# A change to a kernel

A Trainium2 kernel in raw Bass. Each change is traced through the code before it is run; then its result is given, and at the end why.

## The inputs

From the reference program:

~~~python
D_MODEL = 1024
BATCH = 1
SEQ = 256
DEPTH = 4
DEC_BATCH = 8
DEC_SEQ = 4
PAST_LEN = 256
PAGE_SIZE = 128
N_MIXERS = 3
N_A = (DEPTH + 2) // 3
N_B = (DEPTH + 1) // 3
N_C = DEPTH // 3
D_FF = 2816
NORM_EPS = 1e-6
RWKV_HEAD_DIM = 64
RWKV_HEADS = D_MODEL // RWKV_HEAD_DIM
RWKV_DECAY_LORA = 64
RWKV_AAA_LORA = 64
RWKV_MV_LORA = 32
RWKV_GATE_LORA = 160
RWKV_LNX_EPS = 64e-5
DIFF_HEADS = 8
DIFF_HEAD_DIM = 64
DIFF_E = 2 * DIFF_HEAD_DIM
DIFF_WIDTH = DIFF_HEADS * DIFF_E
SUBLN_EPS = 1e-5
Q_BLOCK = 128
REL_BUCKETS = 32
REL_MAX_EXACT = 16
REL_MAX_DIST = 128
GDN_HEADS = 8
GDN_DK = 128
GDN_DV = 128
GDN_CONV = 4
GDN_CHUNK = 64
GDN_QKV = GDN_HEADS * (2 * GDN_DK + GDN_DV)
GDN_IN = GDN_QKV + GDN_HEADS * GDN_DV + 2 * GDN_HEADS
kernel_name = 'hybrid_rwkv7_diffattn_gdn_macaron_step'
~~~

The reference program's inputs, by name, type and shape:

~~~text
x_prompt: float32 [1, 256, 1024]
x_sample: float32 [8, 4, 1024]
state_rwkv_wkv: float32 [2, 8, 16, 64, 64]
state_rwkv_shift: float32 [2, 8, 1024]
cache_attn_k: float32 [1, 20, 128, 8, 128]
cache_attn_v: float32 [1, 20, 128, 8, 128]
state_gdn: float32 [1, 8, 8, 128, 128]
state_gdn_conv: float32 [1, 8, 3, 3072]
page_table: int32 [8, 2]
norm_w: float32 [4, 3, 1024]
final_norm_w: float32 [1024]
ffn_w_gate: float32 [4, 2, 1024, 2816]
ffn_w_up: float32 [4, 2, 1024, 2816]
ffn_w_down: float32 [4, 2, 2816, 1024]
rwkv_mu: float32 [2, 6, 1024]
rwkv_w_rkv: float32 [2, 3, 1024, 1024]
rwkv_w_o: float32 [2, 1024, 1024]
rwkv_w0: float32 [2, 1024]
rwkv_w1: float32 [2, 1024, 64]
rwkv_w2: float32 [2, 64, 1024]
rwkv_a0: float32 [2, 1024]
rwkv_a1: float32 [2, 1024, 64]
rwkv_a2: float32 [2, 64, 1024]
rwkv_g1: float32 [2, 1024, 160]
rwkv_g2: float32 [2, 160, 1024]
rwkv_k_k: float32 [2, 1024]
rwkv_k_a: float32 [2, 1024]
rwkv_r_k: float32 [2, 16, 64]
rwkv_lnx_w: float32 [2, 1024]
rwkv_lnx_b: float32 [2, 1024]
rwkv_v0: float32 [1, 1024]
rwkv_v1: float32 [1, 1024, 32]
rwkv_v2: float32 [1, 32, 1024]
attn_w_qkv: float32 [1, 1024, 3072]
attn_w_o: float32 [1, 1024, 1024]
attn_lambda: float32 [1, 4, 64]
attn_subln_w: float32 [1, 128]
rel_bias: float32 [32, 8]
gdn_w_in: float32 [1, 1024, 4112]
gdn_conv_w: float32 [1, 4, 3072]
gdn_a_log: float32 [1, 8]
gdn_dt_bias: float32 [1, 8]
gdn_norm_w: float32 [1, 128]
gdn_w_o: float32 [1, 1024, 1024]
~~~

## The kernel

This version passes the check below. Parts that the changes do not touch are left out, as marked.

~~~python
import math
import numpy as np
import concourse.bass as bass
from concourse import mybir
from contextlib import ExitStack
D = 1024
SEQ = 256
DEC_B, DEC_T = 8, 4
NS = DEC_B * DEC_T
NT = SEQ + NS
CH = D // 128
DFF = 2816
# ... lines 13 to 15 left out
SLOTS = 4
# ... lines 17 to 21 left out
TOK_TILES = [(0, 128), (128, 128), (256, NS)]
RH = 16
DE = 64
RC = 64
NCHUNK = SEQ // RC
LADDER = 6
GH = 8
GROUP = 4
LEVELS = 7
def constant_table():
    m = np.arange(128)[:, None]
    n = np.arange(128)[None, :]
    parts, at = {}, 0
    cols = []
    def put(name, a):
        nonlocal at
        a = np.asarray(a, np.float32)
        full = np.zeros((128, a.shape[1]), np.float32)
        full[:a.shape[0]] = a
        cols.append(full)
        parts[name] = (at, at + a.shape[1])
        at += a.shape[1]
# ... lines 44 to 46 left out
    m64, n64 = m % RC, np.arange(RC)[None, :]
# ... lines 48 to 50 left out
    for i in range(1, LADDER):
        b = 2 ** i
        put(f"block{i}", (m64 // b == n64 // b + 1) & (m64 // b % 2 == 1))
    put("strict4", ((n > m) & (m // DEC_T == n // DEC_T))[:NS, :NS])
    put("incl4", ((n >= m) & (m // DEC_T == n // DEC_T))[:NS, :NS])
# ... lines 56 to 61 stand in the diff
    put("reset", np.broadcast_to(reset, (128, NT)))
    put("strict128", n > m)
    put("incl128", n >= m)
    put("after128", n < m)
# ... lines 66 to 84 left out
def attention_constants():
    parts, cols, at = {}, [], 0
    def put(name, a):
        nonlocal at
        full = np.zeros((128, a.shape[1]), np.float32)
        full[:a.shape[0]] = a
        cols.append(full)
        parts[name] = (at, at + a.shape[1])
        at += a.shape[1]
# ... lines 94 to 105 left out
    for r in range(4):
        own = (2 * r + row // 64)[:, None] == (np.arange(NS) // DEC_T)[None, :]
# ... lines 108 to 113 left out
def program(nc, t, stages):
# ... lines 115 to 119 left out
    with ctx:
        def sb(name, shape, dt=f32):
            return ctx.enter_context(nc.sbuf_tensor(name, shape, dt))
        def sem(name):
            return ctx.enter_context(nc.semaphore(name))
        x = sb("x", [128, CH, NT])
        h = sb("h", [128, CH, NT])
        ring = sb("ring", [128, SLOTS, 4096])
        work_at = nc.sbuf_base
        work = sb("work", [128, 12, CH, NT])
# ... lines 130 to 145 left out
        def const(name, p=128, n=None):
            a, b = CONST_COLS[name]
            return consts[0:p, a:b if n is None else a + n]
        ident = const("ident")
# ... lines 150 to 152 left out
        bank = [ctx.enter_context(nc.psum_tensor(f"bank{i}", [128, 512], f32)) for i in range(8)]
# ... lines 154 to 161 left out
        half_done = sem("half_done")
# ... lines 163 to 179 left out
        def vec(ap2d, n):
            at = len(rows)
# ... lines 182 to 206 left out
        def lora_units(j):
            kq = "(k q) n -> q k n"
            first = [(0, 128, 8, 64, t["rwkv_w1"][j].rearrange(kq, q=128)),
# ... lines 210 to 246 left out
        def W(i):
            return work[:, i]
        def by_feature(at):
            return prm[:, at:at + CH].unsqueeze(2).broadcast_to([128, CH, NT])
        R_, K_, V_, SW_, XX_, GATE_, BONUS_, XM0_, XM1_, A_, SV_, LORA_ = range(12)
# ... lines 252 to 304 stand in the diff
        shift_transposed = sem("shift_transposed")
        last_cols_ready = sem("last_cols_ready")
# ... lines 307 to 309 left out
        v_stored = sem("v_stored")
# ... lines 311 to 317 left out
        kk_ssq = sem("kk_ssq")
        kk_rms = sem("kk_rms")
# ... lines 320 to 330 stand in the diff
        x_ready = sem("x_ready")
        y_raw = sem("y_raw")
        y_ready = sem("y_ready")
        xy_raw = sem("xy_raw")
        rhs_raw = sem("rhs_raw")
        rhs_ready = sem("rhs_ready")
# ... lines 337 to 350 stand in the diff
        mean_raw = sem("mean_raw")
        centered = sem("centered")
# ... lines 353 to 359 left out
        state_out_ready_dve = sem("state_out_ready_dve")
        prompt_state_stored = sem("prompt_state_stored")
        chunk_tok_raw = sem("chunk_tok_raw")
        chunk_tok_ready = sem("chunk_tok_ready")
        chunk_a_raw = sem("chunk_a_raw")
# ... lines 365 to 368 left out
        so_raw = sem("so_raw")
        st_new_raw = sem("st_new_raw")
# ... lines 371 to 376 left out
            def after(s_, n=1):
                seen[s_] = seen.get(s_, 0) + n
                eng.wait_ge(s_, seen[s_])
# ... lines 380 to 456 left out
        sdiff_ready = ue_ready
        so2_raw = sem("so2_raw")
# ... lines 459 to 464 stand in the diff
        chunk_u_ready = pageT_ready_act
# ... lines 466 to 553 left out
        at = 0
# ... lines 555 to 610 left out
        def _(pe):
# ... lines 612 to 660 left out
            def rwkv(s, j):
# ... lines 662 to 717 left out
                for c in range(CH):
                    after(kk_squared)
                    nc.tensor.matmul(bank[c][:, 0:NT], blk64, W(LORA_)[:, c, :], start=True, stop=True).then_inc(kk_ssq, 1)
                for c in range(CH):
                    after(rk_ready)
                    after(kk_rms)
                    nc.tensor.matmul(bank[c][:, 0:NT], blk64, W(BONUS_)[:, c, :], start=True, stop=True).then_inc(rk_sum, 1)
                after(mixed_ready)
                for c in range(NCHUNK):
                    chunk_matrices(c)
                    if c:
# ... lines 729 to 738 stand in the diff
                for c in range(CH):
# ... lines 740 to 766 stand in the diff
                    nc.tensor.matmul(bank[c][:, 0:NT], blk64, W(PI_)[:, c, :], start=True, stop=True).then_inc(var_raw, 1)
                after(sd_ready, 8)
                after(og_ready, 8)
                square(b + 8, W(O_), 0, lambda d: None)
            def ladder(tn, levels, NL, Xm, XT, Ym, x_half=0, between=lambda k: None):
                after(xt_start)
                for e in range(2):
                    for q in range(2):
                        last = nc.tensor.transpose(bank[(4, 7)[e]][0:tn, 128 * q:128 * q + tn], XT[0:tn, 2 * e + q, 0:tn],
                                                   ident[0:tn, 0:tn])
                    last.then_inc(x0_raw, 1)
                between(0)
                for l in range(1, levels):
                    after(nl_ready)
                    for e in range(2):
                        after(x_ready)
                        for q in range(2):
                            i = 2 * e + q
                            last = nc.tensor.matmul(bank[(4, 7)[e]][0:tn, 128 * q:128 * q + tn], NL[0:tn, (l - 1) % NL.shape[1], i, 0:tn],
                                                    Xm[0:tn, i, 0:tn], start=True, stop=True)
                        last.then_inc(y_raw, 1)
                    for e in range(2):
                        after(y_ready)
                        for q in range(2):
                            i = 2 * e + q
                            if l < levels - 1:
                                c = 256 * x_half + 128 * q
                                nc.tensor.matmul(bank[5 + e][0:tn, c:c + tn], XT[0:tn, i, 0:tn], Ym[0:tn, i, 0:tn],
                                                 start=True, stop=True)
                            c = 256 * (1 - x_half) + 128 * q
                            last = nc.tensor.matmul(bank[5 + e][0:tn, c:c + tn], Ym[0:tn, i, 0:tn],
                                                    XT[0:tn, i, 0:tn], start=True, stop=True)
                        last.then_inc(xy_raw, 1)
                    between(l)
                after(x_ready, 2)
# ... lines 802 to 885 left out
            def chunk_output(c, g):
# ... lines 887 to 890 left out
                for q in range(4):
                    hp = 4 * g + q
                    for i in range(3):
                        for r in HALVES:
                            nc.tensor.matmul(bank[OS_BANK[g]][r, 64 * q:64 * q + 64],
                                             (T64, RU, v)[i][r, hp, :],
                                             (W(RT_)[r, hp, t], a[r, hp, 0, 0:64], a[r, hp, 1, 0:64])[i],
                                             start=(i == 0), stop=(i == 2), skip_group_check=True)
                    for i in range(2):
                        for r in HALVES:
# ... lines 901 to 951 stand in the diff
                pe.wait_ge(h_ready, 8 * (s + 1))
# ... lines 953 to 963 left out
                for i, (t0, tn) in enumerate(TOK_TILES):
                    for w, (src, raw, ready) in enumerate(((1, ktok_raw, ktok_ready), (2, vtok_raw, vtok_ready))):
# ... lines 966 to 970 left out
                        last.then_inc(raw, 1)
# ... lines 972 to 1182 left out
            for s, (kind, n) in enumerate(stages):
# ... lines 1184 to 1194 left out
                if kind == "ffn":
# ... lines 1196 to 1199 left out
                    with pe.Fori(0, 2) as i:
                        for j in range(4):
                            half = j % 2
# ... lines 1203 to 1223 left out
        def _(act):
# ... lines 1225 to 1233 left out
            def high_part(u, e):
                raw, k = weight_piece(u, e)
# ... lines 1236 to 1238 left out
            def rwkv(s, j):
# ... lines 1240 to 1274 left out
                nc.scalar.activation(W(AT_), W(XX_), ACT.Exp).then_inc(p_prev_ready, 1)
                for c in range(NCHUNK):
                    for a in range(3):
                        after(chunk_tok_raw)
                        nc.scalar.copy(tok[c % 2][a][:, :, :].rearrange("p c n -> p (c n)"), bank[TOK_BANK[a]][:, :]).then_inc(chunk_tok_ready, 1)
# ... lines 1280 to 1282 left out
                    for l in range(LADDER - 1):
                        for g in range(2):
                            after(inv_raw)
                            nc.scalar.copy(both[:, 4 * g:4 * g + 4].rearrange("p c w n -> p (c w n)"), bank[X_BANK[g]][:, :]).then_inc(inv_ready, 1)
# ... lines 1287 to 1289 left out
                    for g in range(2):
                        after(inv_raw)
                        nc.scalar.copy(XTfin[:, 4 * g:4 * g + 4, :],
# ... lines 1293 to 1311 stand in the diff
                for c in range(CH):
# ... lines 1313 to 1318 stand in the diff
                    for e in range(2):
                        after(y_raw)
                        nc.scalar.copy(Ym[0:tn, 2 * e:2 * e + 2, 0:tn], pairs((4, 7)[e])[0:tn, 0, :, 0:tn]).then_inc(y_ready, 1)
                    between(l)
            def chunk_rhs(g):
                after(chunk_r_raw)
                nc.scalar.copy(RU[:, 4 * g:4 * g + 4, :].rearrange("p c n -> p (c n)"), bank[RU_BANK[g]][:, 0:256]).then_inc(chunk_r_ready, 1)
# ... lines 1326 to 1348 stand in the diff
                    for d in range(8):
                        act.wait_ge(half_done, HD(b + 2 * i + d // 4, d % 4 // 2 + 1))
                        nc.scalar.activation(W(dst)[:, d, :], bank[d][:, 0:NT], ACT.Copy,
# ... lines 1352 to 1355 left out
                nc.scalar.copy(fbias, bank[0][0:AH, 0:FN]).then_inc(fb_ready, 1)
                after(sbias_raw)
                nc.scalar.copy(sbias[:, :], bank[1][:, 0:SK]).then_inc(sbias_ready, 1)
# ... lines 1359 to 1524 left out
        def _(dve):
# ... lines 1526 to 1549 left out
            def link(ins):
                steps[0] += 1
                ins.then_inc(dve_step, 1)
                dve.wait_ge(dve_step, steps[0])
            V = nc.vector
            TT = nc.vector.tensor_tensor
            def rwkv(s, j):
# ... lines 1557 to 1623 left out
                TT(W(BT_), W(BT_), W(PI_), ALU.mult).then_inc(mixed_ready, 1)
                for c in range(NCHUNK):
                    for k in range(4):
                        after(chunk_a_raw)
                        TT(amat[c % 2][:, 2 * k:2 * k + 2].rearrange("p c k n -> p (c k) n"),
                           bank[A_BANK[k]][:, :].rearrange("p (m n) -> p m n", n=128),
                           causal64.unsqueeze(1).broadcast_to([128, 4, 128]), ALU.mult).then_inc(chunk_a_ready, 1)
                        if k % 2:
                            dve.wait_ge(chunk_a_ready, 4 * NCHUNK * j + 4 * c + k + 1)
                            heads = slice(2 * k - 2, 2 * k + 2)
                            link(TT(Yc[:, heads], amat[c % 2][:, heads, 0, 64:128], first64.unsqueeze(1).broadcast_to([128, 4, 64]), ALU.mult))
                            TT(Yc[:, heads], Yc[:, heads], ident64.unsqueeze(1).broadcast_to([128, 4, 64]), ALU.add).then_inc(inv_start, 1)
                    for l in range(1, LADDER):
                        for g in range(2):
                            after(invy_raw)
                            TT(Yc[:, 4 * g:4 * g + 4], bank[Y_BANK[g]][:, 0:256].rearrange("p (c n) -> p c n", n=64),
# ... lines 1640 to 1670 stand in the diff
                for c in range(CH):
                    after(sd_ready)
                    link(V.reciprocal(W(PI_)[:, c, :], W(PI_)[:, c, :]))
                    link(TT(W(O_)[:, c, :], W(O_)[:, c, :], W(PI_)[:, c, :], ALU.mult))
                    lw, lb = LNW + 8 * j + c, LNB + 8 * j + c
# ... lines 1676 to 1683 stand in the diff
                    dve.wait_ge(half_done, HD(unit + c // 4, c % 4 // 2 + 1))
                    TT(x[:, c, :], x[:, c, :], bank[c][:, 0:NT], ALU.add).then_inc(x_updated, 1)
            def ladder(tn, levels, nt, Xboth, t_at=1, between=lambda k: None):
                many = lambda a: a.unsqueeze(1).broadcast_to([tn, GROUP, tn])
                xt = Xboth[0:tn, t_at, :, 0:tn]
                link(TT(xt, nt, many(const("level0", tn, tn)), ALU.mult))
                TT(xt, xt, many(const("ident", tn, tn)), ALU.add).then_inc(xt_start, 1)
                for e in range(2):
                    after(x0_raw)
                    V.tensor_copy(Xboth[0:tn, 1 - t_at, 2 * e:2 * e + 2, 0:tn], pairs((4, 7)[e])[0:tn, 0, :, 0:tn]).then_inc(x_ready, 1)
                between(0)
                for l in range(1, levels):
                    w = slice(0, 2) if l < levels - 1 else slice(t_at, t_at + 1)
                    for e in range(2):
                        after(xy_raw)
                        both = Xboth[0:tn, w, 2 * e:2 * e + 2, 0:tn]
                        TT(both, both, pairs(5 + e)[0:tn, w, :, 0:tn], ALU.add).then_inc(x_ready, 1)
                    between(l)
            def chunk_output(c, g):
                heads = slice(4 * g, 4 * g + 4)
                after(chunk_os_raw)
# ... lines 1705 to 1730 stand in the diff
                link(TT(lamw[:, 0, :], lamw[:, 0, :], lamw[:, 1, :], ALU.mult))
# ... lines 1732 to 1997 left out
        def _(pool):
            pool.dma_start(consts[:, :], t["consts"]).then_inc(consts_in, 16)
            for i in range(3):
                t0, tn = TOK_TILES[i]
# ... lines 2002 to 2010 left out
            def rwkv_loads(s, j):
                pool.wait_ge(x_updated, 8 * (s + 1))
                pool.dma_start(shift_rows, t["state_rwkv_shift"][j]).then_inc(shift_in, 16)
                if j:
                    pool.wait_ge(v_stored, 16)
                    pool.dma_start(W(BONUS_), vfirst_dram).then_inc(vfirst_in, 16)
            def rwkv(s, j):
# ... lines 2018 to 2020 left out
                pool.dma_start(t["rwkv_shift_s"][j], shift_out[1:9, :]).then_inc(shift_out_stored, 16)
# ... lines 2022 to 2048 stand in the diff
                    if l > depth:
                        after(y_raw, 2)
                    nc.gpsimd.tensor_tensor(NL[0:tn, (l - 1) % depth, :, 0:tn], nt,
                                            const(f"level{l}", tn, tn).unsqueeze(1).broadcast_to([tn, GROUP, tn]), ALU.mult)\
                      .then_inc(nl_ready, 1)
                after(y_raw, 2 * min(levels - 1, depth))
            def attention_loads(s):
                pool.wait_ge(x_updated, 8 * (s + 1))
                pool.dma_start(acon, t["attn_consts"]).then_inc(attn_in, 16)
                pool.dma_start(lamw.rearrange("p a n -> p (a n)"),
                               t["attn_lambda"][0].rearrange("a n -> (a n)").unsqueeze(0).broadcast_to([128, 256])).then_inc(attn_in, 16)
                pool.dma_start(rel_ext[0:BUCKETS], t["rel_bias"]).then_inc(attn_in, 16)
                pool.dma_start(page_ids[:, :], t["page_table"].rearrange("b g -> (b g)").unsqueeze(0)).then_inc(page_ids_in, 16)
# ... lines 2062 to 2073 left out
            def attention(s):
# ... lines 2075 to 2081 left out
                for i, (t0, tn) in enumerate(TOK_TILES):
                    for w, (name, ready) in enumerate((("attn_k", ktok_ready), ("attn_v", vtok_ready))):
                        after(ready)
                        if i < 2:
                            dst = t[name + "_p"][0, 0, t0:t0 + tn].rearrange("t h e -> t (h e)")
                        else:
                            dst = t[name + "_s"][0].rearrange("b t h e -> (b t) (h e)")
# ... lines 2089 to 2099 left out
            def gdn(s):
                src = t["state_gdn"][0].rearrange("b h k v -> h k b v")
                dst = t["gdn_state_s"][0].rearrange("b h k v -> h k b v")
# ... lines 2103 to 2179 left out
~~~

## The check

Each version is built for the chip and then run in the instruction-level simulator with its race detector on. The run must end, and the outputs must be finite and agree with the reference within bounds. A version can fail by a data race, a semaphore race, a deadlock, NaN or inf, wrong values, a read of memory that it has not written, or a refusal by the build. The simulator fills memory that was never written with NaN and refuses most reads of bytes that still belong to an earlier tile.

## Change 1, to the kernel above

~~~diff
--- before.py
+++ after.py
@@ -56,6 +56,14 @@
     for i in range(LEVELS):
         b = 2 ** i
         put(f"level{i}", (n // b == m // b + 1) & (n // b % 2 == 1))
+    half, tm, tn = m64 // NS, m64 % NS, n64 % NS
+    own = (tm // DEC_T == tn // DEC_T) & (tn >= tm + (n64 >= NS))
+    put("causal4", own)
+    solve = (half == 1) & (n64 >= NS)
+    put("ident4", solve & (tm == tn))
+    put("first4", solve & (tn == tm + 1) & (tn % 2 == 1))
+    put("second4", solve & (tn // 2 == tm // 2 + 1) & (tn // 2 % 2 == 1))
+    put("row_seq", tm // DEC_T == np.arange(DEC_B)[None, :])
     reset = np.ones(NT)
     reset[0:SEQ:RC] = 0
     reset[SEQ::DEC_T] = 0
@@ -252,53 +260,44 @@
         AT_, BT_, KT_, RT_, O_, P_, PI_, KN_ = SW_, XX_, K_, R_, XM0_, XM0_, XM1_, SV_
         lora_h = W(LORA_)
         scr = wflat[:, 8 * CH * NT:12 * CH * NT]
-        tokV, tokB, tokK = (scr[:, 1024 * i:1024 * i + 1024] for i in range(3))
-        AB_flat = sb("intra_ab", [128, 512])[:, :]
-        AB = AB_flat.rearrange("p (h n) -> p h n", h=4)
         tok = [[scr[:, 1536 * i + 512 * a:1536 * i + 512 * a + 512].rearrange("p (c n) -> p c n", n=64) for a in range(3)]
                for i in range(2)]
         amat = [scr[:, 3072 + 2048 * i:5120 + 2048 * i].rearrange("p (c k n) -> p c k n", k=2, n=128) for i in range(2)]
         both = scr[:, 7168:8192].rearrange("p (c w n) -> p c w n", w=2, n=64)
         RU = scr[:, 8192:8704].rearrange("p (c n) -> p c n", n=64)
-        NL = scr[:, 6144:7680].rearrange("p (l h n) -> p l h n", l=3, h=4)
-        X3 = scr[:, 7680:9216].rearrange("p (w h n) -> p w h n", w=3, h=4)
         hflat = h[:, :, :].rearrange("p c n -> p (c n)")
-        Rhs = hflat[:, 0:256]
-        Um = hflat[:, 256:512]
-        Tbd = hflat[:, 512:1536].rearrange("p (c n) -> p c n", n=128)
         PL = hflat[:, 1536:1568].rearrange("p (c n) -> p c n", n=4)
         PLs = hflat[:, 1568:1632].rearrange("p (c n) -> p c n", n=8)
         Tst_flat = hflat[:, 1632:2144]
         Tst = Tst_flat.rearrange("p (c n) -> p c n", n=64)
-        Ttmp = hflat[:, 2144:2272]
         T64, XTfin, Yc = (hflat[:, 512 * i:512 * i + 512].rearrange("p (c n) -> p c n", n=64) for i in range(3))
-        Ym = Tst_flat.rearrange("p (h n) -> p h n", h=4)
-        Amf = scr[:, 3072:4800]
-        Ams = Amf[0:NS, 0:384].rearrange("p (h k n) -> p h k n", h=4, k=3)
-        UE = [(Amf[0:NS, 512:1024], Amf[0:NS, 1024:1536]), (AB_flat[0:NS], scr[0:NS, 6144:6656])]
-        ST = Amf[:, 1536:1600].rearrange("p (w n) -> p w n", w=2)
-        Yms = Amf[0:NS, 1600:1728].rearrange("p (h n) -> p h n", h=4)
-        S0 = scr[0:64, 4800:5824].rearrange("p (b n) -> p b n", n=128)
-        Sout = scr[0:64, 6656:7680].rearrange("p (b n) -> p b n", n=128)
+        seqT = [scr[:, i:i + 1024].rearrange("p (c b n) -> p c b n", b=2, n=64) for i in (0, 3072, 4096, 7168)]
+        seqT_dec = [scr[:, i:i + 1024].rearrange("p (c b n) -> p c b n", b=2, n=64) for i in (5120, 6144, 1536, 8192)]
+        def spare(i, at):
+            return work[:, i, :, at:at + 64]
+        seqA, solve0, solve1, seqV = (spare(BT_, 64 * i) for i in range(4))
+        seqKB, seqAST, seqR, seqW = (spare(AT_, 64 * i) for i in range(4))
+        seqUV = spare(RT_, 0)
+        rowsKB = scr[:, 8704:9216].rearrange("p (c n) -> p c n", n=64)
+        rowsV, rowsKB_dec = Tst, seqUV
+        seqBK = [XTfin, Yc, scr[:, 2560:3072].rearrange("p (c n) -> p c n", n=64)] + [spare(RT_, 64 * i) for i in range(1, 4)]
+        seqS = work[:, K_:V_ + 1, :, 0:256].rearrange("p a c n -> p (a c) n")
         lastc = wflat[:, 24 * NT - 100:24 * NT - 28].rearrange("p (c n) -> p c n", n=9)
         ffn_before = {s: sum(k == "ffn" for k, _ in stages[:s]) for s in range(len(stages) + 1)}
         shift_rows = W(SV_).rearrange("p c n -> p (c n)")[0:8, 0:D]
         shift_out = W(SV_).rearrange("p c n -> p (c n)")[0:9, D:2 * D]
         shift_cols = W(LORA_).rearrange("p c n -> p (c n)")[:, 5 * NT:5 * NT + 64].rearrange("p (c b) -> p c b", b=8)
         omka = hflat[:, 2272:2280]
-        bank4h = bank[4][:, :].rearrange("p (h n) -> p h n", n=128)
         def pairs(i):
             return bank[i][:, :].rearrange("p (w h n) -> p w h n", w=2, h=2)
         blk64 = const("blk64")
         reset = const("reset")
+        ident_heads = const("ident64").unsqueeze(1).broadcast_to([128, CH, 64])
         ident64, causal64, first64 = const("ident64"), const("causal64"), const("first64")
         TOK_BANK, A_BANK = (0, 2, 1), (3, 0, 2, 1)
         X_BANK, Y_BANK, RU_BANK, OS_BANK = (3, 1), (0, 2), (4, 5), (6, 7)
-        strict4, incl4 = const("strict4", NS), const("incl4", NS)
         seq4 = const("seq4", NS)
-        HEADS = (3, 0, 1, 2)
         HALVES = (slice(0, 64), slice(64, 128))
-        XT_AT = (0, 2)
         vfirst_dram = nc.dram_tensor("v_first", (128, CH, NT), f32, kind="Internal").ap()
         shift_in = sem("shift_in")
         vfirst_in = sem("vfirst_in")
@@ -320,11 +319,8 @@
         rk_ready = sem("rk_ready")
         rk_sum = sem("rk_sum")
         mixed_ready = sem("mixed_ready")
-        tok_transposed = sem("tok_transposed")
-        tok_ready_act = sem("tok_ready_act")
         tok_ready_dve = sem("tok_ready_dve")
         a_raw = sem("a_raw")
-        a_masked = sem("a_masked")
         xt_start = sem("xt_start")
         nl_ready = sem("nl_ready")
         x0_raw = sem("x0_raw")
@@ -337,14 +333,22 @@
         u_raw = sem("u_raw")
         u_ready = sem("u_ready")
         ot_raw = sem("ot_raw")
-        t_ready = sem("t_ready")
-        state_transposed = sem("state_transposed")
-        state_out_ready = sem("state_out_ready")
         state_stored = sem("state_stored")
         s0_in = sem("s0_in")
-        s0_transposed = sem("s0_transposed")
-        t0_zeroed = sem("t0_zeroed")
-        t0_ready = sem("t0_ready")
+        seq_a_raw = sem("seq_a_raw")
+        seq_a_ready = sem("seq_a_ready")
+        seq_v_raw = sem("seq_v_raw")
+        seq_v_ready = sem("seq_v_ready")
+        seq_rows_ready = sem("seq_rows_ready")
+        seq_kb_raw = sem("seq_kb_raw")
+        seq_kb_ready = sem("seq_kb_ready")
+        seq_t_raw = sem("seq_t_raw")
+        seq_t_ready_act = sem("seq_t_ready_act")
+        seq_t_ready_dve = sem("seq_t_ready_dve")
+        seq_t_decayed = sem("seq_t_decayed")
+        seq_bk_ready = sem("seq_bk_ready")
+        seq_new_raw = sem("seq_new_raw")
+        seq_new_ready = sem("seq_new_ready")
         st_raw = sem("st_raw")
         st_ready = sem("st_ready")
         ue_ready = sem("ue_ready")
@@ -459,6 +463,16 @@
         sub_squared = sem("sub_squared")
         sub_ssq = kk_ssq
         sub_rms = sem("sub_rms")
+        seq_st_raw = st_raw
+        seq_st_ready = st_ready
+        seq_rhs_raw = rhs_raw
+        seq_rhs_ready = rhs_ready
+        seq_w_raw = u_raw
+        seq_w_ready = u_ready
+        seq_u_raw = st_new_raw
+        seq_uv_ready = ue_ready
+        seq_o_raw = so_raw
+        seq_o_ready = sem("seq_o_ready")
         chunk_r_raw = sT_raw
         chunk_r_ready = probT_ready
         chunk_u_raw = ktok_raw
@@ -729,10 +743,15 @@
                         for g in range(2):
                             chunk_rhs(c - 1, g)
                     chunk_inverse(c)
+                after(seq_rows_ready)
+                sample_matrices()
                 for g in range(2):
                     chunk_rhs(NCHUNK - 1, g)
+                sample_rows(2, rowsV, seq_v_raw)
                 for g in range(2):
                     chunk_solve(g)
+                after(s0_in, 16 * 8)
+                sample_transposes(0)
                 for g in range(2):
                     chunk_output(NCHUNK - 1, g)
                 after(chunk_state_ready, 2)
@@ -740,27 +759,31 @@
                     for r in HALVES:
                         last = nc.tensor.matmul(bank[7][r, 64 * c:64 * c + 64], T64[r, c, :], ident64[r], start=True, stop=True)
                 last.then_inc(prompt_state_transposed, 1)
-                after(t0_zeroed)
-                t0, tn = TOK_TILES[2]
-                for a, (src, dst) in enumerate(((V_, tokV), (BT_, tokB), (KT_, tokK))):
-                    for c in range(CH):
-                        last = nc.tensor.transpose(bank[2 * a + c // 4][0:tn, 128 * (c % 4):128 * (c % 4) + 128],
-                                                   W(src)[:, c, t0:t0 + tn], ident)
-                    last.then_inc(tok_transposed, 1)
-                after(tok_ready_act, 2)
-                after(tok_ready_dve)
-                for g in range(4):
-                    for i in HEADS:
-                        hp, r0 = 2 * g + i // 2, 64 * (i % 2)
-                        for kd, (l, r) in enumerate(((BT_, AT_), (KT_, AT_), (BT_, RT_), (KT_, RT_))):
-                            last = nc.tensor.matmul(bank[i][0:tn, 128 * kd:128 * kd + tn],
-                                                    W(l)[r0:r0 + 64, hp, t0:t0 + tn],
-                                                    W(r)[r0:r0 + 64, hp, t0:t0 + tn], start=True, stop=True)
-                        last.then_inc(a_raw, 1)
-                    ladder(tn, 2, NL, X3[:, 1], X3[:, XT_AT[0]], Yms, 1)
-                    for e in range(2):
-                        sample_states(g, e)
-                for c in range(CH):
+                after(seq_rows_ready)
+                sample_rows(4, rowsKB_dec, seq_kb_raw)
+                after(seq_a_ready)
+                after(seq_v_ready)
+                sample_transposes(1)
+                for i in (2, 3):
+                    after(seq_t_ready_act)
+                    after(seq_t_ready_dve)
+                    sample_transposes(i)
+                after(seq_t_ready_act, 2)
+                after(seq_t_ready_dve, 2)
+                sample_solve()
+                after(seq_kb_ready)
+                after(state_out_ready_dve)
+                after(seq_t_decayed)
+                for p in range(2):
+                    sample_state(p)
+                after(seq_o_ready)
+                for c in range(4):
+                    nc.tensor.matmul(bank[c][:, 0:NT], blk64, W(O_)[:, c, :], start=True, stop=True).then_inc(mean_raw, 1)
+                for p in (2, 3):
+                    after(seq_new_ready, 2)
+                    sample_state(p)
+                for c in range(4, CH):
+                    after(seq_new_ready)
                     nc.tensor.matmul(bank[c][:, 0:NT], blk64, W(O_)[:, c, :], start=True, stop=True).then_inc(mean_raw, 1)
                 for c in range(CH):
                     after(o_squared)
@@ -901,51 +924,75 @@
                             last = nc.tensor.matmul(bank[OS_BANK[g]][r, 256 + 64 * q:256 + 64 * q + 64], (bt, kt)[i][r, hp, :],
                                                     (RU, v)[i][r, hp, :], start=(i == 0), stop=(i == 1), skip_group_check=True)
                 last.then_inc(chunk_os_raw, 1)
-            def sample_states(g, e):
-                hp = 2 * g + e
-                after(s0_in, 32)
-                for b in range(DEC_B):
-                    last = nc.tensor.transpose(bank[0][:, 64 * b:64 * b + 64], S0[:, b, :], ident[0:64, 0:64])
-                last.then_inc(s0_transposed, 1)
-                after(t0_ready)
-                for b in range(DEC_B):
-                    c0 = SEQ + DEC_T * b
-                    last = nc.tensor.matmul(bank[1][:, 8 * b:8 * b + 8], Tbd[:, b, :],
-                                            work[:, RT_:AT_ + 1:AT_ - RT_, hp, c0:c0 + DEC_T], start=True, stop=True)
-                last.then_inc(st_raw, 1)
-                after(st_ready)
-                nc.tensor.matmul(bank[2][0:NS, 0:128], ST[:, 1, :], ident, start=True, stop=False, skip_group_check=True)
+            def sample_matrices():
+                for hp in range(CH):
+                    for r in HALVES:
+                        last = nc.tensor.matmul(bank[0][r, 64 * hp:64 * hp + 64], rowsKB[r, hp, :],
+                                                work[r, RT_:AT_ + 1:AT_ - RT_, hp, SEQ:], start=True, stop=True)
+                last.then_inc(seq_a_raw, 1)
+            def sample_rows(at, rows_, signal):
+                for hp in range(CH):
+                    for r in HALVES:
+                        last = nc.tensor.matmul(bank[at][r, 64 * hp:64 * hp + 64], rows_[r, hp, :], ident64[r],
+                                                start=True, stop=True)
+                last.then_inc(signal, 1)
+            def sample_transposes(b):
+                for i in range(2):
+                    for q in range(4):
+                        hp = 4 * i + q
+                        last = nc.tensor.transpose(bank[(1, 3) [i] if b % 2 == 0 else (0, 2)[i]][:, 128 * q:128 * q + 128],
+                                                   seqS[:, 4 * b + hp // 2, 128 * (hp % 2):128 * (hp % 2) + 128], ident)
+                    last.then_inc(seq_t_raw, 1)
+            def sample_solve():
+                st = bank[6][:, :].rearrange("p (c w n) -> p c w n", w=2, n=NS)
+                for hp in range(CH):
+                    for b in range(DEC_B):
+                        for r in HALVES:
+                            c0 = DEC_T * b
+                            last = nc.tensor.matmul(st[r, hp, :, c0:c0 + DEC_T], seqT[b % 4][r, hp, b // 4, :],
+                                                    work[r, RT_:AT_ + 1:AT_ - RT_, hp, SEQ + c0:SEQ + c0 + DEC_T],
+                                                    start=True, stop=True)
+                last.then_inc(seq_st_raw, 1)
+                def over_heads(at, pairs_, signal, first=True, final=True):
+                    for hp in range(CH):
+                        for i, (lhsT, rhs) in enumerate(pairs_):
+                            for r in HALVES:
+                                last = nc.tensor.matmul(bank[at][r, 64 * hp:64 * hp + 64], lhsT[r, hp, :], rhs[r, hp, :],
+                                                        start=(first and i == 0 and hp == 0), stop=final, skip_group_check=True)
+                    last.then_inc(signal, 1)
+                after(seq_st_ready)
+                over_heads(5, ((seqAST, ident_heads), (seqA, seqV)), seq_rhs_raw, final=False)
+                after(seq_rhs_ready)
+                over_heads(1, ((solve0, seqR),), seq_w_raw)
+                after(seq_w_ready)
+                over_heads(5, ((solve1, seqW),), seq_rhs_raw, first=False)
+                after(seq_rhs_ready)
+                over_heads(3, ((solve0, seqR),), seq_u_raw)
+                after(seq_uv_ready)
+                for hp in range(CH):
+                    for r in HALVES:
+                        last = nc.tensor.matmul(bank[0][r, NS * hp:NS * hp + NS], seqUV[r, hp, :], seqA[r, hp, 0:NS], start=True, stop=True)
+                last.then_inc(seq_o_raw, 1)
+            def sample_state(p):
+                after(seq_bk_ready, 2)
+                at = 4 + 2 * (p % 2)
                 for q in range(2):
-                    i = 2 * e + q
-                    last = nc.tensor.matmul(bank[2][0:NS, 64 * q:64 * q + 64], Ams[:, i, 0, :],
-                                            tokV[0:NS, 128 * hp + 64 * q:128 * hp + 64 * q + 64], start=False, stop=True,
-                                            skip_group_check=True)
-                last.then_inc(rhs_raw, 1)
-                after(rhs_ready)
+                    for b in range(4):
+                        for i in range(2):
+                            for e in range(2):
+                                g = (e + i) % 2
+                                nc.tensor.matmul(bank[at + e][HALVES[g], 256 * q + 64 * b:256 * q + 64 * b + 64],
+                                                 seqT_dec[b][HALVES[e], 2 * p + q, g, :], ident64[HALVES[e]],
+                                                 start=(q == 0 and b == 0), stop=False, skip_group_check=True)
                 for q in range(2):
-                    last = nc.tensor.matmul(bank[2][0:NS, 128 + 64 * q:128 + 64 * q + 64], X3[0:NS, XT_AT[0], 2 * e + q, 0:NS],
-                                            Rhs[0:NS, 64 * q:64 * q + 64], start=True, stop=True)
-                last.then_inc(u_raw, 1)
-                after(u_ready)
-                for q in range(2):
-                    i = 2 * e + q
-                    out = bank[3][64 * q:64 * q + 64, 0:NS]
-                    nc.tensor.matmul(out, Um[0:NS, 64 * q:64 * q + 64], Ams[:, i, 1, :], start=True, stop=False)
-                    last = nc.tensor.matmul(out, tokV[0:NS, 128 * hp + 64 * q:128 * hp + 64 * q + 64], Ams[:, i, 2, :],
-                                            start=False, stop=True)
-                last.then_inc(so_raw, 1)
-                for q in range(2):
-                    after(ue_ready)
-                    out = bank[4][64 * q:64 * q + 64, :]
-                    c = slice(128 * hp + 64 * q, 128 * hp + 64 * q + 64)
-                    nc.tensor.matmul(out, tokB[0:NS, c], UE[q][0], start=True, stop=False)
-                    last = nc.tensor.matmul(out, tokK[0:NS, c], UE[q][1], start=False, stop=True)
-                    last.then_inc(st_new_raw, 1)
-                after(t_ready)
-                for b in range(DEC_B):
-                    last = nc.tensor.transpose(bank[5 + b // 4][0:64, 128 * (b % 4):128 * (b % 4) + 128], Tst[:, b, :], ident)
-                last.then_inc(state_transposed, 1)
-                after(state_out_ready, 2)
+                    hp = 2 * p + q
+                    for i in range(2):
+                        for e in range(2):
+                            g = (e + i) % 2
+                            last = nc.tensor.matmul(bank[at + e][HALVES[g], 256 * q:256 * q + 256], seqUV[HALVES[e], hp, :],
+                                                    seqBK[hp % 6][HALVES[e], 4 * g:4 * g + 4, :], start=False, stop=True,
+                                                    skip_group_check=True)
+                last.then_inc(seq_new_raw, 1)
             def attention(s):
                 b = unit_base[s]
                 base = proj_before[s]
@@ -1293,19 +1340,24 @@
                                        bank[X_BANK[g]][:, :].rearrange("p (c w n) -> p c w n", w=2, n=64)[:, :, 1]).then_inc(inv_ready, 1)
                 for g in range(2):
                     chunk_rhs(g)
+                after(seq_v_raw)
+                nc.scalar.copy(seqV, bank[2][:, :].rearrange("p (c n) -> p c n", n=64)).then_inc(seq_v_ready, 1)
                 for g in range(2):
                     chunk_solve(g)
-                tn = NS
-                for a, dst in ((0, tokV), (2, tokK)):
-                    after(tok_transposed, 1 if a == 0 else 2)
-                    for i in range(2):
-                        last = nc.scalar.copy(dst[0:tn, 512 * i:512 * i + 512], bank[2 * a + i][0:tn, :])
-                    last.then_inc(tok_ready_act, 1)
-                for g in range(4):
-                    ladder(tn, 2, Yms)
+                sample_transposed(0)
+                after(seq_kb_raw)
+                nc.scalar.copy(seqKB, bank[4][:, :].rearrange("p (c n) -> p c n", n=64)).then_inc(seq_kb_ready, 1)
+                for i in range(1, 4):
+                    sample_transposed(i)
+                for raw, dst, at, ready in ((seq_st_raw, seqAST, 6, seq_st_ready), (seq_rhs_raw, seqR, 5, seq_rhs_ready),
+                                            (seq_w_raw, seqW, 1, seq_w_ready), (seq_rhs_raw, seqR, 5, seq_rhs_ready)):
+                    after(raw)
+                    nc.scalar.copy(dst, bank[at][:, :].rearrange("p (c n) -> p c n", n=64)).then_inc(ready, 1)
+                for p in range(4):
+                    after(seq_new_raw)
+                    dst = seqS[:, p:16:4, :].rearrange("p b (q e k) -> p e b q k", q=2, e=2)
                     for e in range(2):
-                        sample_states(g, e)
-                after(state_stored, 32)
+                        nc.scalar.copy(dst[:, e], bank[4 + 2 * (p % 2) + e][:, :].rearrange("p (q b k) -> p b q k", q=2, b=4)).then_inc(seq_new_ready, 1)
                 for c in range(CH):
                     after(centered)
                     nc.scalar.activation(W(PI_)[:, c, :], W(O_)[:, c, :], ACT.Square).then_inc(o_squared, 1)
@@ -1313,6 +1365,8 @@
                     after(var_raw)
                     nc.scalar.activation(W(PI_)[:, c, :], bank[c][:, 0:NT], ACT.Sqrt, scale=1.0 / DE,
                                          bias=eps_col[:, 2:3]).then_inc(sd_ready, 1)
+                after(prompt_state_stored, 32)
+                after(state_stored, 16 * 8)
             def ladder(tn, levels, Ym, between=lambda k: None):
                 between(0)
                 for l in range(1, levels):
@@ -1326,23 +1380,10 @@
             def chunk_solve(g):
                 after(chunk_u_raw)
                 nc.scalar.copy(RU[:, 4 * g:4 * g + 4, :].rearrange("p c n -> p (c n)"), bank[RU_BANK[g]][:, 256:512]).then_inc(chunk_u_ready, 1)
-            def sample_states(g, e):
-                after(s0_transposed)
-                src = bank[0][:, :].rearrange("p (b n) -> p b n", n=64)
-                nc.scalar.copy(Tbd[0:64, :, 0:64], src[0:64])
-                nc.scalar.copy(Tbd[64:128, :, 64:128], src[64:128]).then_inc(t0_ready, 1)
-                after(st_raw)
-                nc.scalar.copy(ST[:, :, :].rearrange("p w (b t) -> p w b t", t=DEC_T),
-                               bank[1][:, 0:64].rearrange("p (b w t) -> p w b t", w=2, t=DEC_T)).then_inc(st_ready, 1)
-                after(rhs_raw)
-                nc.scalar.copy(Rhs[0:NS, 0:128], bank[2][0:NS, 0:128]).then_inc(rhs_ready, 1)
-                after(u_raw)
-                nc.scalar.copy(Um[0:NS, 0:128], bank[2][0:NS, 128:256]).then_inc(u_ready, 1)
-                after(state_transposed, 1)
-                if g or e:
-                    after(state_stored, 32)
-                for i in range(2):
-                    nc.scalar.copy(Sout[:, 4 * i:4 * i + 4, :], bank[5 + i][0:64, :].rearrange("p (b n) -> p b n", n=128)).then_inc(state_out_ready, 1)
+            def sample_transposed(b):
+                after(seq_t_raw)
+                nc.scalar.copy(seqT[b][:, 0:4].rearrange("p c b n -> p (c b n)"), bank[0 if b % 2 else 1][:, :]).then_inc(seq_t_ready_act, 1)
+                after(seq_t_raw)
             def attention(s):
                 b = unit_base[s]
                 for i, dst in enumerate((0, 1, 2)):
@@ -1640,31 +1681,28 @@
                                const(f"block{l}").unsqueeze(1).broadcast_to([128, 4, 64]), ALU.mult).then_inc(invy_ready, 1)
                         if c and l in (2, 3):
                             chunk_output(c - 1, l - 2)
+                after(seq_a_raw)
+                over = lambda name: const(name).unsqueeze(1).broadcast_to([128, CH, 64])
+                link(TT(seqA, bank[0][:, :].rearrange("p (c n) -> p c n", n=64), over("causal4"), ALU.mult))
+                link(TT(solve0, seqA, over("first4"), ALU.mult))
+                TT(solve0, solve0, over("ident4"), ALU.add)
+                TT(solve1, seqA, over("second4"), ALU.mult).then_inc(seq_a_ready, 1)
+                sample_transposed(0)
                 for g in range(2):
                     chunk_output(NCHUNK - 1, g)
                 after(prompt_state_transposed)
                 V.tensor_copy(Tst.rearrange("p c n -> p (c n)"), bank[7][:, :]).then_inc(state_out_ready_dve, 1)
-                link(V.memset(Tbd, 0.0))
-                V.memset(Ttmp, 0.0).then_inc(t0_zeroed, 1)
-                t0, tn = TOK_TILES[2]
-                after(tok_transposed, 2)
-                for i in range(2):
-                    last = V.tensor_copy(tokB[0:tn, 512 * i:512 * i + 512], bank[2 + i][0:tn, :])
-                last.then_inc(tok_ready_dve, 1)
-                after(tok_transposed)
-                for g in range(4):
-                    for i in HEADS:
-                        after(a_raw)
-                        src = bank[i][0:tn, :].rearrange("p (k n) -> p k n", k=4)
-                        TT(AB[0:tn, i, 0:tn], src[:, 0, 0:tn], strict4, ALU.mult)
-                        TT(Ams[:, i, 0, :], src[:, 1, 0:tn], strict4, ALU.mult)
-                        last = TT(Ams[:, i, 1:3, :], src[:, 2:4, 0:tn], incl4.unsqueeze(1).broadcast_to([tn, 2, tn]), ALU.mult)
-                    last.then_inc(a_masked, 1)
-                    after(a_masked)
-                    ladder(tn, 2, AB[0:tn, :, 0:tn], X3[:, 0:2], 0)
-                    for e in range(2):
-                        sample_states(j, g, e)
-                after(state_transposed)
+                for i in range(1, 4):
+                    sample_transposed(i)
+                dve.wait_ge(seq_t_ready_dve, 4 * (j + 1))
+                after(seq_t_ready_act, 4)
+                for i in range(4):
+                    last = TT(seqT_dec[i], seqT[i], PLs[:, :, i:DEC_B:4].unsqueeze(3).broadcast_to([128, CH, 2, 64]), ALU.mult)
+                last.then_inc(seq_t_decayed, 1)
+                after(seq_u_raw)
+                TT(seqUV, bank[3][:, :].rearrange("p (c n) -> p c n", n=64), seqV, ALU.add).then_inc(seq_uv_ready, 1)
+                after(seq_o_raw)
+                TT(W(O_)[:, :, SEQ:], bank[0][:, 0:NS * CH].rearrange("p (c n) -> p c n", n=NS), seqAST[:, :, 0:NS], ALU.add).then_inc(seq_o_ready, 1)
                 for c in range(CH):
                     after(mean_raw)
                     V.scalar_tensor_tensor(W(O_)[:, c, :], bank[c][:, 0:NT], -1.0 / DE, W(O_)[:, c, :], ALU.mult, ALU.add).then_inc(centered, 1)
@@ -1676,8 +1714,7 @@
                     link(V.tensor_scalar(W(O_)[:, c, :], W(O_)[:, c, :], prm[:, lw:lw + 1], prm[:, lb:lb + 1], ALU.mult, ALU.add))
                     link(TT(W(O_)[:, c, :], W(O_)[:, c, :], W(BONUS_)[:, c, :], ALU.add))
                     TT(W(O_)[:, c, :], W(O_)[:, c, :], W(GATE_)[:, c, :], ALU.mult).then_inc(og_ready, 1)
-                if not j:
-                    dve.wait_ge(v_stored, 16)
+                after(state_stored, 16 * 8)
                 add_to_x(b + 8)
             def add_to_x(unit):
                 for c in range(CH):
@@ -1705,26 +1742,9 @@
                 V.tensor_copy(W(O_)[:, heads, RC * c:RC * c + RC], bank[OS_BANK[g]][:, 0:256].rearrange("p (c n) -> p c n", n=64))
                 link(TT(T64[:, heads], T64[:, heads], bank[OS_BANK[g]][:, 256:512].rearrange("p (c n) -> p c n", n=64), ALU.add))
                 TT(T64[:, heads], T64[:, heads], PL[:, heads, c:c + 1].broadcast_to([128, 4, 64]), ALU.mult).then_inc(chunk_state_ready, 1)
-            def sample_states(jj, g, e):
-                hp = 2 * g + e
-                ue = lambda src: src.unsqueeze(1).broadcast_to([NS, DEC_B, 64])
-                own = seq4.unsqueeze(2).broadcast_to([NS, DEC_B, 64])
-                dve.wait_ge(u_ready, 8 * jj + hp + 1)
-                for q in range(2):
-                    u_apart, v_apart = (a.rearrange("p (b n) -> p b n", b=DEC_B) for a in UE[q])
-                    TT(u_apart, ue(Um[0:NS, 64 * q:64 * q + 64]), own, ALU.mult)
-                    TT(v_apart, ue(tokV[0:NS, 128 * hp + 64 * q:128 * hp + 64 * q + 64]), own, ALU.mult).then_inc(ue_ready, 1)
-                after(so_raw)
-                TT(W(O_)[:, hp, SEQ:], bank[3][:, 0:NS], ST[:, 0, :], ALU.add)
-                after(st_new_raw, 2)
-                if hp:
-                    after(state_transposed)
-                else:
-                    after(prompt_state_stored, 32)
-                src = bank[4][:, :].rearrange("p (b n) -> p b n", n=64)
-                TT(Tst[0:64], Tbd[0:64, :, 0:64], src[0:64], ALU.add)
-                link(TT(Tst[64:128], Tbd[64:128, :, 64:128], src[64:128], ALU.add))
-                TT(Tst, Tst, PLs[:, hp, :].unsqueeze(2).broadcast_to([128, DEC_B, 64]), ALU.mult).then_inc(t_ready, 1)
+            def sample_transposed(b):
+                after(seq_t_raw, 2)
+                V.tensor_copy(seqT[b][:, 4:8].rearrange("p c b n -> p (c b n)"), bank[2 if b % 2 else 3][:, :]).then_inc(seq_t_ready_dve, 1)
             def attention(s):
                 b = unit_base[s]
                 after(attn_in, 48)
@@ -2022,27 +2042,37 @@
                 if not j:
                     pool.wait_ge(proj_evac, base + 28 + 8)
                     pool.dma_start(vfirst_dram, W(V_)).then_inc(v_stored, 16)
-                s0_src = t["state_rwkv_wkv"][j].rearrange("b h v k -> v b h k")
-                s_dst = t["rwkv_wkv_s"][j].rearrange("b h v k -> v b h k")
-                def load_s0(hp):
-                    for e in range(2):
-                        pool.dma_start(S0[:, :, 64 * e:64 * e + 64], s0_src[:, :, 2 * hp + e, :]).then_inc(s0_in, 16)
+                pool.wait_ge(v_stored, 16)
+                pool.wait_ge(chunk_a_raw, 4 * NCHUNK * (j + 1))
+                for g in range(2):
+                    src = t["state_rwkv_wkv"][j, 4 * g:4 * g + 4].rearrange("b (q h) v k -> h v (b q) k", h=4)
+                    for i in range(4):
+                        pool.dma_start(seqS[HALVES[g], :, 64 * i:64 * i + 64], src[i]).then_inc(s0_in, 16)
+                nc.gpsimd.memset(rowsV[:, :, NS:64], 0.0)
+                nc.gpsimd.tensor_copy(rowsV[:, :, 0:NS], W(V_)[:, :, SEQ:])
+                for i, src in enumerate((K_, BT_)):
+                    last = nc.gpsimd.tensor_copy(rowsKB[:, :, NS * i:NS * i + NS], W(src)[:, :, SEQ:])
+                last.then_inc(seq_rows_ready, 1)
+                for i, src in enumerate((K_, BT_)):
+                    last = nc.gpsimd.tensor_tensor(rowsKB_dec[:, :, NS * i:NS * i + NS].rearrange("p c (b t) -> p c b t", t=DEC_T),
+                                                   W(src)[:, :, SEQ:].rearrange("p c (b t) -> p c b t", t=DEC_T),
+                                                   PLs.unsqueeze(3).broadcast_to([128, CH, DEC_B, DEC_T]), ALU.mult)
+                last.then_inc(seq_rows_ready, 1)
                 after(state_out_ready_dve)
                 dst = t["rwkv_wkv_p"][j, 0].rearrange("(c e) v k -> e v c k", e=2)
                 for e in range(2):
                     pool.dma_start(dst[e], Tst[64 * e:64 * e + 64, :, :]).then_inc(prompt_state_stored, 16)
-                for g in range(4):
-                    after(a_masked)
-                    nl_levels(NS, 2, AB[0:NS, :, 0:NS], NL)
-                    if g == 0:
-                        load_s0(0)
-                    for hp in (2 * g, 2 * g + 1):
-                        after(s0_transposed)
-                        if hp < CH - 1:
-                            load_s0(hp + 1)
-                        after(state_out_ready, 2)
-                        for e in range(2):
-                            pool.dma_start(s_dst[:, :, 2 * hp + e, :], Sout[:, :, 64 * e:64 * e + 64]).then_inc(state_stored, 16)
+                after(seq_kb_ready)
+                for hp in range(CH):
+                    if hp >= 6:
+                        pool.wait_ge(seq_new_raw, 4 * j + 1)
+                    nc.gpsimd.tensor_tensor(seqBK[hp % 6], seqKB[:, hp:hp + 1, :].broadcast_to([128, DEC_B, 64]),
+                                            const("row_seq").unsqueeze(2).broadcast_to([128, DEC_B, 64]), ALU.mult).then_inc(seq_bk_ready, 1)
+                after(seq_new_ready, CH)
+                for g in range(2):
+                    dst = t["rwkv_wkv_s"][j, 4 * g:4 * g + 4].rearrange("b (q h) v k -> h v (b q) k", h=4)
+                    for i in range(4):
+                        pool.dma_start(dst[i], seqS[HALVES[g], :, 64 * i:64 * i + 64]).then_inc(state_stored, 16)
             def nl_levels(tn, levels, nt, NL):
                 depth = NL.shape[1]
                 for l in range(1, levels):
~~~

### Trace

1. The diff, in order.
   - Constants: adds `causal4`, `ident4`, `first4`, `second4` (64 columns each) and `row_seq` (8).
   - Buffers: removes `intra_ab`. Adds `seqT`, `seqT_dec`, `rowsKB` in `scr`, spares in slots BT_, AT_, RT_, and `seqS` over K_ and V_ columns 0:256.
   - Semaphores: new `seq_*` names, some aliases of `st_raw`, `rhs_raw`, `u_raw`, `ue_ready`, `so_raw`.
   - PE: `sample_matrices`, `sample_rows`, `sample_transposes`, `sample_solve`, `sample_state`.
   - ACT: seqV, seqKB, seqT halves, solve copies, state evacuation.
   - DVE: masks, seqT halves, decay, seqUV, O_.
   - Pool: 8 loads, row packing, seqBK, 8 stores.

2. Space. Five constants add 264 columns, 1056 bytes. `intra_ab` gave up 2048 bytes. `scr` has 4·8·288 = 9216 elements, and `seqT_dec[3]` ends at 8192+1024 = 9216, so it fits.

3. Overlaps in `scr`. seqT: 0:1024 (tok[0]), 3072:5120 (amat[0]), 7168:8192 (both). seqT_dec: 5120:7168 (amat[1]), 1536:2560 (tok[1]), 8192:9216 (RU and rowsKB). The last chunk is 3 and uses index 1, while seqT[0] lies in tok[0]. Does the decay overwrite tok[1], amat[1] or RU early? DVE decays after `after(seq_t_ready_act, 4)`, whose fourth copy needs PE's `sample_transposes(3)`, issued after `chunk_output(3)`. Matmuls complete in program order, as the Trainium skill's page on TensorE states. Closed.

4. Does the load into `seqS` destroy K_ or V_ in use? Pool waits `v_stored` 16 and `chunk_a_raw` 16·(j+1), the last A product of chunk 3. The token transposes use banks (0,2,1), which A_BANK (3,0,2,1) reuses after evacuation, and ACT and DVE consume them in that order. The transpose issue lines themselves are left out. The sample columns 256:288 are outside the load.

5. `rowsKB_dec` is RT_ 0:64. At chunk_a_raw 16, outputs of chunks 0 and 1 are past on PE, since DVE pairs `chunk_output(c - 1, l - 2)` with inverse c. `seqBK[3..5]` are RT_ 64:256, read as late as chunk 3; Pool writes them only after `seq_kb_ready`, behind PE's `sample_rows(4, ...)` after the last output. Closed by that wait.

6. Load layout. `"b (q h) v k -> h v (b q) k"` gives strides 65536 for b and 16384 for q, with four q, so (b q) merges. `seqS[64g+v, 4b+q, 64h+k]` holds head 4q+h. For hp=5, index 4b+2 and columns 128:256 hold heads 10 and 11, which is pair 5. The transpose gives seqT[b][(e,k), hp, g, v], and the solve reads `seqT[b % 4][r, hp, b // 4, :]`; b=6 takes seqT[2], g=1. Correct.

7. Transpose banks. b=0: banks 1 and 3; b=1: 0 and 2. ACT reads 1 or 0, DVE 3 or 2. Bank 0 held seqA's source, closed by `after(seq_a_ready)`; bank 2 held V, closed by `after(seq_v_ready)`. b=2 waits for one copy on each engine, b=3 for the second. seq_t_raw rises by 8; ACT consumes 1+1 four times, DVE 2 four times.

8. Algebra. Rows 0:32 are K, 32:64 are B; columns 0:32 are R, 32:64 are A. causal4 is inclusive for R and strict for A. With D = I+N1, the inverse in a group of four is D + D·N2·D: bank 1 gets D on rhs, bank 5 adds N2 times it, bank 3 gets D on the sum. seqV rows 32:64 are zero from the memset, so seqUV is V above u. The output adds `seqAST[:, :, 0:NS]`, the R part of the state product. Consistent.

9. PSUM flags. `over_heads` starts only at hp=0, i=0 on each half; other columns find cleared bits and overwrite, then i=1 adds. The second bank 5 call has `first=False` and adds on set bits. Bank 1 and bank 3 calls start afresh. In `sample_state`, q=0,b=0 starts once for each of the four (bank, half) pairs; the remaining identity products overwrite and the seqBK products add. The Trainium skill's PSUM page gives exactly this behaviour. The row tile e always writes bank at+e, so the two row tiles do not share one there.

10. State update. seqT_dec is decayed by PLs at batches i and i+4, and rowsKB_dec by PLs per k and batch. `row_seq` keeps one batch's tokens in K and B halves. Evacuation `seqS[:, p:16:4, :]` selects 4b+p with columns 128q+64e+k. It matches the load layout. ACT overwrites seqS after all transposes.

11. Counts. seq_bk_ready: 8 against 2·4. Pool's hp 6 and 7 overwrite seqBK[0] and [1] after `seq_new_raw` 4j+1, when `sample_state(0)` is done. seq_new_ready: 8; PE takes 2+2+4, so mean c=4 waits for 5 (bank 4), c=7 for 8 (bank 7). Banks 0 to 3 for the first means are freed by seq_o_ready and the earlier waits. Bank 7 held the prompt state until DVE's Tst copy; `state_out_ready_dve` and the later `seq_t_decayed` both cover it. rhs_raw is 2 against 2; st, u, ue, so and st_new are 1 against 1.

12. Could PI_ (scr 0:2304) be squared while seqT_dec is read? DVE centers c=0..3 before `sample_state(2)`, but ACT squares only after taking the fourth `seq_new_raw`. PE has then finished reading. Closed.

13. Same-engine reads. seqA and solve0's product pass through `link`; seqT_dec reads own copies behind `dve.wait_ge(seq_t_ready_dve, 4 * (j + 1))`. Pool's readers and writers keep the same partitions, and its operands are all SBUF. DVE takes at most one PSUM input in each operation, and the patterns have at most three free dims.

14. Cycle check. Pool's rows depend on chunk_a_raw; PE on rows and loads; ACT copies V, solves, then transposed(0); DVE masks, then transposed(0), then chunk output. Each producer precedes its consumer, and hp 6 needs only state 0. No cycle appears.

15. Removed waits. DVE's `v_stored` wait is covered by Pool's wait and state_stored 128. `prompt_state_stored` moves from DVE to ACT; Tst's next writer, Pool in the next layer, follows it through ACT. Later users of the shared semaphores in gdn and attention, and of names such as `strict4`, are left out.

16. Weighing: no printed line gives a fault. The riskiest access is the load over K_ and V_, closed by `pool.wait_ge(v_stored, 16)` and `pool.wait_ge(chunk_a_raw, 4 * NCHUNK * (j + 1))`. The residual risk is in the unprinted lines. The forecast is a pass.

Verdict before the run: it passes the check (chance of passing: 77 in 100).

### Result

The version passed the check. It also gave the right result on a Trainium2 chip.

## Why change 1 passed

A near version failed with a data race:

~~~text
RaceCondition: Single-core race (core 0)
READ(ring) without proper synchronization with prior op WRITE(ring) that updates slot3_full to 224, but this READ only waited on slot3_full >= 208. The prior op is SDMA packets on HWDGE queue of SP (qSPDynamicHW) engines 0,1,2,3,4,5,6,7,8,9,10,11,12,13,14,15 (#57 on engine 0).
Prior Instruction I-182 :  SP DMACopy wait:S[half_done]>=80 out=[dt.float32@ring_set+12288:[[16384, 128], [512, 4], [1, 512]]] in=[dt.float32@in_rwkv_w_o_set:[[1024, 128], [131072, 4], [1, 512]]] queue=qSPDynamicHW mode=Copy oob_is_err=True cce_op=AluOpType.bypass single_packet=False ant_dge_precooked=True  update:S[slot3_full]+=16
[cut]
~~~

From that version to this one:

~~~diff
--- before.py
+++ after.py
@@ -765,8 +765,8 @@
                 after(seq_v_ready)
                 sample_transposes(1)
-                for b in (2, 3):
+                for i in (2, 3):
                     after(seq_t_ready_act)
                     after(seq_t_ready_dve)
-                    sample_transposes(b)
+                    sample_transposes(i)
                 after(seq_t_ready_act, 2)
                 after(seq_t_ready_dve, 2)
@@ -1348,6 +1348,6 @@
                 after(seq_kb_raw)
                 nc.scalar.copy(seqKB, bank[4][:, :].rearrange("p (c n) -> p c n", n=64)).then_inc(seq_kb_ready, 1)
-                for b in range(1, 4):
-                    sample_transposed(b)
+                for i in range(1, 4):
+                    sample_transposed(i)
                 for raw, dst, at, ready in ((seq_st_raw, seqAST, 6, seq_st_ready), (seq_rhs_raw, seqR, 5, seq_rhs_ready),
                                             (seq_w_raw, seqW, 1, seq_w_ready), (seq_rhs_raw, seqR, 5, seq_rhs_ready)):
@@ -1693,10 +1693,10 @@
                 after(prompt_state_transposed)
                 V.tensor_copy(Tst.rearrange("p c n -> p (c n)"), bank[7][:, :]).then_inc(state_out_ready_dve, 1)
-                for b in range(1, 4):
-                    sample_transposed(b)
+                for i in range(1, 4):
+                    sample_transposed(i)
                 dve.wait_ge(seq_t_ready_dve, 4 * (j + 1))
                 after(seq_t_ready_act, 4)
-                for b in range(4):
-                    last = TT(seqT_dec[b], seqT[b], PLs[:, :, b:DEC_B:4].unsqueeze(3).broadcast_to([128, CH, 2, 64]), ALU.mult)
+                for i in range(4):
+                    last = TT(seqT_dec[i], seqT[i], PLs[:, :, i:DEC_B:4].unsqueeze(3).broadcast_to([128, CH, 2, 64]), ALU.mult)
                 last.then_inc(seq_t_decayed, 1)
                 after(seq_u_raw)
~~~

The easiest break is a Python name. In `rwkv(s, j)`, PE ends with `square(b + 8, W(O_), 0, lambda d: None)` and DVE with `add_to_x(b + 8)`. Both need `b` to be the projection-unit base. The new loops run before those calls, and Python keeps a loop variable after its loop. The passing version writes `for i in (2, 3)` on PE and `for i in range(1, 4)` and `for i in range(4)` on DVE, so `b` survives. `for b in range(DEC_B)` stands in a separate function, `sample_solve`, where `b` is local.

In the near version PE's `for b in (2, 3)` and DVE's last `for b in range(4)` both leave `b` at 3. Each call then names unit 11 whatever the stage's base is. The message shows the effect: a read of `ring` waited for `slot3_full` >= 208, while the `rwkv_w_o` load it needed raises that semaphore to 224. The message does not print the reader; it is likely PE's `square`, whose body is left out. DVE's `half_done` threshold was wrong too, but its effect was not run separately.

The deciding rule is Python scoping, read in the code; the message supplies the missed wait. The ACT rename protects no later printed use in its `rwkv`. A chip run of the near version was not run.

The trace in hindsight. The forecast was right. No single step settled the main naming risk: steps 3 to 14 closed the buffer, bank, layout and count risks, but none examined whether `b` still held the unit base at `square(b + 8, ...)` and `add_to_x(b + 8)`.

Step 12 is false in "DVE centers c=0..3 before `sample_state(2)`": PE issues only the four mean matmuls first and does not wait on `centered`. Its conclusion holds through ACT's fourth `seq_new_raw`.

Steps 4 and 15 touch left-out lines; the passing run settles those doubts for the simulated program. Step 15 also calls Pool in the next layer the next writer of `Tst` without support: `Tst` lies in `hflat`, and `pe.wait_ge(h_ready, 8 * (s + 1))` points to `h` being written again for each stage, by lines that are left out.

To carry over. When a change adds inline Python loops to a long kernel function, check whether each loop variable reuses a name read later, such as a unit base that selects semaphore thresholds.
